# A change to a kernel

A Trainium2 kernel in raw Bass. Each change is traced through the code before it is run; then its result is given, and at the end why.

## The inputs

From the reference program:

~~~python
D_MODEL = 1024
BATCH = 1
SEQ = 256
DEPTH = 2
N_A_LAYERS = DEPTH // 2
N_B_LAYERS = DEPTH - N_A_LAYERS
N_DENSE = (DEPTH + 1) // 2
N_MOE = DEPTH // 2
HGRN_HEADS = 8
HGRN_HEAD_DIM = D_MODEL // HGRN_HEADS
HGRN_CHUNK = 64
NSA_HEADS = 16
NSA_KV_HEADS = 4
NSA_HPG = NSA_HEADS // NSA_KV_HEADS
NSA_HEAD_DIM = D_MODEL // NSA_HEADS
N_BRANCH = 3
CMP_BLOCK = 32
CMP_STRIDE = 16
CMP_HIDDEN = 256
SLC_BLOCK = 64
SLC_TOP = 16
WINDOW = 512
Q_BLOCK = 128
REL_BUCKETS = 32
REL_MAX_DIST = 2048
FFN_DIM = 2816
N_EXPERTS = 8
TOP_K = 2
EXPERT_DIM = 3584
NORM_EPS = 1e-6
NEG_INF = -1e30
FORCE_BONUS = 1e4
kernel_name = "hybrid_hgrn2_nsa_yoco_moe"
_drawn_inputs = setup_inputs
def setup_inputs(seed: int = 0) -> dict:
    key = jax.random.key(seed)
    ks = jax.random.split(key, 32)
    f32 = jnp.float32
    H, dh, G = NSA_HEADS, NSA_HEAD_DIM, NSA_KV_HEADS
    def nrm(k, shape, fan_in):
        return jax.random.normal(k, shape, f32) * fan_in ** -0.5
    def gain(k, shape):
        return 1.0 + 0.02 * jax.random.normal(k, shape, f32)
    return {
        'x': jax.random.normal(ks[0], (BATCH, SEQ, D_MODEL), f32),
        'norm_mix_g': gain(ks[1], (DEPTH, D_MODEL)),
        'norm_ffn_g': gain(ks[2], (DEPTH, D_MODEL)),
        'a_w_in': nrm(ks[3], (N_A_LAYERS, D_MODEL, 4 * D_MODEL), D_MODEL),
        'a_w_out': nrm(ks[4], (N_A_LAYERS, D_MODEL, D_MODEL), D_MODEL),
        'a_onorm_g': gain(ks[5], (N_A_LAYERS, HGRN_HEAD_DIM)),
        'lb_param': 0.1 * jax.random.normal(ks[6], (DEPTH, D_MODEL), f32),
        'kv_norm_g': gain(ks[7], (D_MODEL,)),
        'w_kv': nrm(ks[8], (D_MODEL, N_BRANCH * 2 * G * dh), D_MODEL),
        'k_norm_g': gain(ks[9], (N_BRANCH, dh)),
        'cmp_pos_k': 0.02 * jax.random.normal(ks[10], (CMP_BLOCK, dh), f32),
        'cmp_w1_k': nrm(ks[11], (CMP_BLOCK * dh, CMP_HIDDEN), CMP_BLOCK * dh),
        'cmp_w2_k': nrm(ks[12], (CMP_HIDDEN, dh), CMP_HIDDEN),
        'cmp_pos_v': 0.02 * jax.random.normal(ks[13], (CMP_BLOCK, dh), f32),
        'cmp_w1_v': nrm(ks[14], (CMP_BLOCK * dh, CMP_HIDDEN), CMP_BLOCK * dh),
        'cmp_w2_v': nrm(ks[15], (CMP_HIDDEN, dh), CMP_HIDDEN),
        'b_w_in': nrm(ks[16], (N_B_LAYERS, D_MODEL, H * dh + N_BRANCH * H), D_MODEL),
        'b_w_out': nrm(ks[17], (N_B_LAYERS, H * dh, D_MODEL), H * dh),
        'b_qnorm_g': gain(ks[18], (N_B_LAYERS, dh)),
        'rel_bias': 0.2 * jax.random.normal(ks[19], (REL_BUCKETS, H), f32),
        'ffn_w_gu': nrm(ks[20], (N_DENSE, D_MODEL, 2 * FFN_DIM), D_MODEL),
        'ffn_w_down': nrm(ks[21], (N_DENSE, FFN_DIM, D_MODEL), FFN_DIM),
        'moe_router': nrm(ks[22], (N_MOE, D_MODEL, N_EXPERTS), D_MODEL),
        'moe_w_gu': nrm(ks[23], (N_MOE, N_EXPERTS, D_MODEL, 2 * EXPERT_DIM), D_MODEL),
        'moe_w_down': nrm(ks[24], (N_MOE, N_EXPERTS, EXPERT_DIM, D_MODEL), EXPERT_DIM),
    }
def setup_inputs(seed=0):
    import zlib
    import numpy as np
    out = dict(_drawn_inputs(seed))
    spreads = {}
    factors = {'kv_norm_g': 5.87,
     'k_norm_g': 4.062,
     'cmp_pos_k': 22.76,
     'cmp_pos_v': 35.645,
     'b_qnorm_g': 3.703}
    for name, (base, spread) in spreads.items():
        noise = np.random.default_rng([zlib.crc32(name.encode()), seed]).standard_normal(out[name].shape)
        drawn = base * np.exp(spread * noise) if base else spread * noise
        out[name] = __import__('jax').numpy.asarray(drawn.astype(out[name].dtype))
    for name, factor in factors.items():
        out[name] = (out[name] * factor).astype(out[name].dtype)
    return out
~~~

## The kernel

This version passes the check below. Parts that the changes do not touch are left out, as marked.

~~~python
import math
from contextlib import ExitStack
import numpy as np
import concourse.bass as bass
from concourse import mybir
F32 = mybir.dt.float32
F32R = mybir.dt.float32r
I32 = mybir.dt.int32
U32 = mybir.dt.uint32
ALU = mybir.AluOpType
ACT = mybir.ActivationFunctionType
AX = mybir.AxisListType
P = 128
D = 1024
KC = D // P
T = 256
TT = T // P
BANKS = 8
RING, SLOT = 6, 2048
PAIRS = 3
# ... lines 21 to 30 left out
NEG = -1e30
E, ED = 8, 3584
EK = ED // P
# ... lines 34 to 40 stand in the diff
        if (kind == "dn" and j > 0) or (kind != "dn" and j < NPAIR)]
# ... lines 42 to 48 stand in the diff
    d = np.maximum(dist, 0)
    exact = BUCKETS // 2
    large = exact + (np.log(np.maximum(d, 1).astype(np.float32) / np.float32(exact))
                     / np.float32(math.log(MAXDIST / exact)) * np.float32(BUCKETS - exact)).astype(np.int32)
    return np.where(d < exact, d, np.minimum(large, BUCKETS - 1))
def constants():
    p = np.arange(P)
    c = {}
    c["ident"] = np.eye(P)
# ... lines 58 to 62 left out
    c["slots"] = np.tile(np.arange(TILE)[None, :], (P, 1))
# ... lines 64 to 88 left out
def job_table():
# ... lines 90 to 103 left out
    for tt in range(TT):
# ... lines 105 to 108 left out
    for tt in range(TT):
# ... lines 110 to 125 left out
    for tt in range(TT):
# ... lines 127 to 147 left out
    for tt in range(TT):
# ... lines 149 to 158 left out
    for b in range(4):
        job(("mixB", b))
# ... lines 161 to 168 left out
    for n in range(4):
        job(("htok", n), 2 + n)
    base, turns = list(used), {}
# ... lines 172 to 182 stand in the diff
    for b in range(2):
        inner(("y", b), 4 + b)
    for n in range(2):
        inner(("gather", n), 6 + n)
    per = [used[b] - base[b] for b in range(BANKS)]
    return jobs, base, turns, per
def stream_table():
    names = [(n, b) for n in ("f", "i", "g", "q", "mixA") for b in range(4)]
    for j in range(FFN // 256 + 1):
        if j < FFN // 256:
            names += [("ga", j), ("up", j)]
        if j:
            names += [("dn", j - 1)]
# ... lines 196 to 199 left out
    raw, pair, slots, pairs = {}, {}, [0] * RING, [0] * PAIRS
# ... lines 201 to 208 left out
def trunk(nc, ins, out):
    J, JBASE, JTURN, JPER = job_table()
    HALVES, RAW, RAW_BASE, PAIR, PAIR_BASE = stream_table()
    CPOS, CWIDTH = layout(constants())
    ctx = ExitStack()
    with ctx:
        def sb(name, shape, dt=F32):
            return ctx.enter_context(nc.sbuf_tensor(name, shape, dt))
        def sem(name):
            return ctx.enter_context(nc.semaphore(name))
# ... lines 219 to 223 left out
        with nc.sbuf_tensor("silu_g", [P, KC, T], F32) as silu_g:
            pass
        hid = sb("hid", [P, 2, 2, 512], F32R)
        hT = sb("hT", [P, KC, T])
        xn = sb("xn", [P, KC, T])
# ... lines 229 to 232 left out
        w_router = sb("w_router", [P, KC, E])
        w_gate = sb("w_gate", [P, KC, 3 * HB])
        w2 = sb("w2", [P, 2, 2, 2, DH])
        tb = sb("tb", [BUCKETS + 1, HB])
        AR = 15500
# ... lines 238 to 243 stand in the diff
        def area(at, *shape, parts=P):
            n = int(np.prod(shape))
            assert at + n <= AR, (at, n)
            v = arena[0:parts, at:at + n]
            if len(shape) == 1:
                return v
            letters = "abcd"[:len(shape)]
            return v.rearrange(f"p ({' '.join(letters)}) -> p {' '.join(letters)}",
                               **{x: s for x, s in zip(letters[1:], shape[1:])})
        x_in = area(0, TT, D)
        rows = area(2048, P)
        FG = area(0, KC, T)
        BC = area(2048, KC, T)
# ... lines 257 to 295 left out
        xtok = area(0, TT, D)
        acc = area(2048, TT, D)
        xg_hi = x_hi[:, 0:KC * TILE].rearrange("p (c t) -> p c t", c=KC)
        xg_lo = x_lo[:, 0:KC * TILE].rearrange("p (c t) -> p c t", c=KC)
        HM = area(4096, 2, 512)
# ... lines 301 to 317 stand in the diff
        prod = area(10642, ITEMS, TURNS * E)
        poscand = area(11026, TT, TURNS * E)
        route_f = area(11074, ITEMS)
        route = area(11090, 2 * ITEMS).bitcast(I32)
        lgT = area(11122, T, parts=E)
        bank_full = [sem(f"bank_full{b}") for b in range(BANKS)]
        bank_free = [sem(f"bank_free{b}") for b in range(BANKS)]
        slot_ready = [sem(f"slot_ready{s}") for s in range(RING)]
        x_loaded, const_loaded = sem("x_loaded"), sem("const_loaded")
        rows_loaded, small_loaded = sem("rows_loaded"), sem("small_loaded")
        onehot_loaded, ones_row = sem("onehot_loaded"), sem("ones_row")
        eps_set = sem("eps_set")
        hi_ready = [sem(f"hi_ready{m}") for m in range(PAIRS)]
        lo_ready = [sem(f"lo_ready{m}") for m in range(PAIRS)]
        half_used, w1_used = sem("half_used"), sem("w1_used")
        x_hi_ready, x_lo_ready, hid_hi, hid_lo = sem("x_hi_ready"), sem("x_lo_ready"), sem("hid_hi"), sem("hid_lo")
        squared, rstd_ready, xn_ready = sem("squared"), sem("rstd_ready"), sem("xn_ready")
        act_step, dve_step, pool_step = sem("act_step"), sem("dve_step"), sem("pool_step")
        lb_diff, lb_ready, fgate_ready = sem("lb_diff"), sem("lb_ready"), sem("fgate_ready")
        logf_ready, k_ready, cum_ready = sem("logf_ready"), sem("k_ready"), sem("cum_ready")
        mid_ready, end_ready = sem("mid_ready"), sem("end_ready")
        exp_qm, exp_km, exp_qs, exp_ke, dec_ready = [sem(n) for n in ("exp_qm", "exp_km", "exp_qs", "exp_ke", "dec_ready")]
        km_ready, ke_ready, am_zero = sem("km_ready"), sem("ke_ready"), sem("am_zero")
        state_used = sem("state_used")
        osq_ready, ors_ready, oa_ready = sem("osq_ready"), sem("ors_ready"), sem("oa_ready")
        down_used = sem("down_used")
        rows_out, bias_in, p2_ready = sem("rows_out"), sem("bias_in"), sem("p2_ready")
        xkv_ready, shifted, keys_copied, rc_ready = sem("xkv_ready"), sem("shifted"), sem("keys_copied"), sem("rc_ready")
        gelu_ready, sq_b, rs_b, norm_b, gates_ready = [sem(n) for n in ("gelu_ready", "sq_b", "rs_b", "norm_b", "gates_ready")]
        pc_shift, pc_exp, pc_ready = sem("pc_shift"), sem("pc_exp"), sem("pc_ready")
# ... lines 348 to 354 stand in the diff
            b, k = J[job]
            if k:
# ... lines 357 to 362 left out
        def evacuated(eng, job):
            b, k = J[job]
            eng.wait_ge(bank_free[b], k + 1)
        def halves_used(eng, name):
            if name[0] == "dn" and name[1] < FFN // 256 - 1:
# ... lines 368 to 385 left out
        def make_lo(eng, name):
            m, k = PAIR[name]
            eng.wait_ge(hi_ready[m], k + 1)
            eng.tensor_tensor(w_lo[:, m, :], ring[:, RAW[name][0], :], w_hi[:, m, :].bitcast(F32), ALU.subtract).then_inc(lo_ready[m], 1)
# ... lines 390 to 406 left out
        for m, (kind, j, half) in enumerate(ITEM):
# ... lines 408 to 420 left out
        def item_lo(eng, m, i):
            eng.wait_ge(hi_ready[m % PAIRS], pair_count(m, i) + 1)
            eng.tensor_tensor(w_lo[:, m % PAIRS, :], ring[:, m % RING, :], w_hi[:, m % PAIRS, :].bitcast(F32),
                              ALU.subtract).then_inc(lo_ready[m % PAIRS], 1)
        def item_refill_hi(eng, m, i):
            item_half_used(eng, m, i)
            n = m + PAIRS
            item_hi(eng, n % PER_ITEM, i + n // PER_ITEM)
# ... lines 429 to 434 stand in the diff
        def state_read(eng, c):
            if (c + 1) % (NCH // TT) == 0:
# ... lines 437 to 446 left out
        block = ctx.enter_context(nc.Block())
        @block.sync
        def _(sp):
            sp.dma_start(x_in, ins["x"][0].rearrange("(a p) d -> p a d", p=P)).then_inc(x_loaded, 16)
            w_in, w_out_a = ins["a_w_in"][0], ins["a_w_out"][0]
            gu, down = ins["ffn_w_gu"][0], ins["ffn_w_down"][0]
# ... lines 453 to 456 left out
            def slot_read(old):
                if old in PAIR:
                    sp.wait_ge(lo_ready[PAIR[old][0]], PAIR[old][1] + 1)
                elif old[1] % 2 == 0:
                    sp.wait_ge(w1_used, old[1] // 2 + 1)
                else:
                    filled(sp, ("hid", old[1] // 2))
            sp.wait_ge(rows_loaded, 16 * 11)
            for n, name in enumerate(HALVES):
# ... lines 466 to 469 left out
                kind, c = name
                by_cols = ring[:, s, :].rearrange("p (k n) -> p k n", k=KC)
                by_rows = ring[:, s, :].rearrange("p (k n) -> p k n", k=2)
                if kind in which:
                    sp.dma_start(by_cols, columns(w_in, which[kind] * D + 256 * c, 256)).then_inc(slot_ready[s], 16)
                elif kind == "mixA":
                    sp.dma_start(by_cols, columns(w_out_a, 256 * c, 256)).then_inc(slot_ready[s], 16)
                elif kind in ("ga", "up"):
                    at = (FFN if kind == "up" else 0) + 256 * c
                    sp.dma_start(by_cols, columns(gu, at, 256)).then_inc(slot_ready[s], 16)
                elif kind == "dn":
                    sp.dma_start(by_rows, down[256 * c:256 * c + 256, :].rearrange("(k p) n -> p k n", p=P)).then_inc(slot_ready[s], 16)
                elif kind in ("kv0", "k", "v"):
                    at = 512 * c + (256 if kind == "v" else 0) if kind != "kv0" else 256 * c
                    sp.dma_start(by_cols, columns(kv, at, 256)).then_inc(slot_ready[s], 16)
                elif kind == "qB":
                    sp.dma_start(by_cols, columns(w_b, 256 * c, 256)).then_inc(slot_ready[s], 16)
                elif kind == "w1":
                    w1 = ins["cmp_w1_k" if c < 2 else "cmp_w1_v"].rearrange("(a k p) n -> a p k n", a=2, p=P)
                    sp.dma_start(by_cols, w1[c % 2]).then_inc(slot_ready[s], 16)
                else:
                    sp.dma_start(by_cols, columns(w_out_b, 256 * c, 256)).then_inc(slot_ready[s], 16)
# ... lines 492 to 505 left out
            def after_dense(m, i):
# ... lines 507 to 509 left out
                else:
                    sp.wait_ge(lo_ready[(m - RING) % PAIRS], pair_count(m - RING, 0) + 1)
            def after_item(m, i):
                n, i = (m - RING, i) if m >= RING else (m - RING + PER_ITEM, i - 1)
                sp.wait_ge(lo_ready[n % PAIRS], pair_count(n, i) + 1)
            load_item(0, 0, after_dense)
            with sp.Fori(1, E) as i:
                load_item(i, i, after_item)
            sp.wait_ge(routed, 1)
            n_items = sp.value_load(route[0:1, ITEMS:ITEMS + 1], min_val=E, max_val=ITEMS - 1)
            with sp.If(n_items > E):
                with sp.Fori(E, n_items) as i:
                    e = sp.value_load(route[0:1, bass.ds(i, 1)], min_val=0, max_val=E - 1)
                    load_item(i, e, after_item)
            for m in range(PAIRS):
# ... lines 525 to 532 stand in the diff
        def _(pool):
            pool.memset(tb[BUCKETS:BUCKETS + 1, :], 1.0).then_inc(ones_row, 1)
            pool.wait_ge(ones_row, 1)
            for b in range(4):
# ... lines 537 to 539 left out
                pool.tensor_scalar(v, v, -1.0, 1.0, ALU.mult, ALU.add).then_inc(k_ready, 1)
            pool.wait_ge(k_ready, 4)
            for b in range(4):
                v = slice(2 * b, 2 * b + 2)
                pool.wait_ge(exp_km, b + 1)
                pool.tensor_tensor(KM[:, v, :], KM[:, v, :], FG[:, v, :], ALU.mult).then_inc(km_ready, 1)
                pool.wait_ge(exp_ke, b + 1)
                pool.tensor_tensor(KE[:, v, :], KE[:, v, :], FG[:, v, :], ALU.mult).then_inc(ke_ready, 1)
# ... lines 548 to 556 left out
            pool.dma_start(scratch.ap().rearrange("p h x -> h p x"),
                           biasrow[:, 0:row].unsqueeze(1).to_broadcast([HB, P, row])).then_inc(rows_out, 16)
            pool.wait_ge(rows_out, 16)
            pool.dma_start(BD, bass.AP(scratch, P - 1, [[HB * row - 1, P], [row, HB], [1, T]])).then_inc(bias_in, 16)
# ... lines 561 to 571 left out
                    v = [KT[x, br, :, :].rearrange("p (j r) t -> p r j t", r=2)[:, par, :, :] for x in (here, there)]
                    pool.dma_start(v[1], v[0]).then_inc(keys_copied, 16)
            for u, (tt, h) in enumerate(units):
# ... lines 575 to 584 stand in the diff
            act.activation(OT[:, 4 * j:4 * j + 4, P * tt:P * tt + P], ps[:, k, :].rearrange("p (c t) -> p c t", c=4),
                           ACT.Copy).then_inc(bank_free[k], 1)
        @block.scalar
        def _(act):
            steps = [0]
            def link(ins_):
                steps[0] += 1
                ins_.then_inc(act_step, 1)
                act.wait_ge(act_step, steps[0])
# ... lines 594 to 608 left out
            act.dma_start(w_gate[:, :, :], ins["b_w_in"][0].rearrange("(k p) n -> p k n", p=P)[:, :, D:D + 3 * HB]).then_inc(small_loaded, 16)
# ... lines 610 to 615 left out
            def norm_stats(s, sources, meanwhile=lambda: None):
                for b in range(4):
                    evacuated(act, (sources, b))
                    act.activation(xn[:, 2 * b:2 * b + 2, :], hT[:, 2 * b:2 * b + 2, :], ACT.Square).then_inc(squared, 1)
                meanwhile()
                b = filled(act, ("sum", s))
                act.activation(rstd[:, :], ps[:, b, 0:T], ACT.Ln, bias=eps[:, :], scale=1.0 / D).then_inc(bank_free[b], 1)
# ... lines 623 to 626 left out
            def norm_hi(s):
                for b in range(4):
                    act.wait_ge(xn_ready, KC * s + 2 * b + 2)
# ... lines 630 to 759 left out
            act.activation(KCT, ps[:, k, 0:G * NCMP], ACT.Copy).then_inc(bank_free[k], 1)
            k = filled(act, ("kcsum",))
            act.activation(kcsq, ps[:, k, 0:G * NCMP], ACT.Ln, bias=eps[:, :], scale=1.0 / DH).then_inc(bank_free[k], 1)
# ... lines 763 to 768 stand in the diff
                    act.wait_ge(row_max, s + 1)
                    for br in range(2):
# ... lines 771 to 801 left out
            act.activation(tw[:, :, 1:2], tw[:, :, 0:1], ACT.Sigmoid).then_inc(top_sig, 1)
            act.activation(tw[:, :, 2:3], tw[:, :, 0:1], ACT.Sigmoid, scale=-1.0).then_inc(top_sig, 1)
# ... lines 804 to 812 left out
            for n in range(4):
                k = filled(act, ("htok", n))
                act.activation(acc[:, n // 2, 512 * (n % 2):512 * (n % 2) + 512], ps[:, k, :], ACT.Copy).then_inc(bank_free[k], 1)
            act.wait_ge(counted, 1)
            n_items = act.value_load(route[0:1, ITEMS:ITEMS + 1], min_val=E, max_val=ITEMS - 1)
            with act.Fori(0, n_items) as i:
                def hidden_hi(j):
                    b, k = bank_count(("hT", j), i)
                    act.wait_ge(bank_full[b], k + 1)
                    if j >= 2:
                        item_half_used(act, ITEM.index(("dn", j - 2, 1)), i)
                    act.activation(hid[:, j % 2, 0, :], ps[:, b, :], ACT.Copy).then_inc(hid_hi, 1)
                for m, (kind, j, half) in enumerate(ITEM):
# ... lines 826 to 831 stand in the diff
                        b, k = bank_count(("gate", j), i)
                        act.wait_ge(bank_full[b], k + 1)
                        bu, ku = bank_count(("up", j - 2), i) if j >= 2 else bank_count(("up", NPAIR - 1 - j), i - 1)
# ... lines 835 to 838 left out
                    if kind == "dn" and j == NPAIR - 2:
                        if half == 0:
                            hidden_hi(NPAIR - 1)
                        b, k = bank_count(("gather", half), i)
# ... lines 843 to 845 left out
        def _(dve):
            steps = [0]
            def link(ins_):
                steps[0] += 1
                ins_.then_inc(dve_step, 1)
                dve.wait_ge(dve_step, steps[0])
            dve.memset(eps[:, :], EPS).then_inc(eps_set, 1)
            for b in range(4):
                k = filled(dve, ("xT", b))
                dve.tensor_copy(hT[:, 2 * b:2 * b + 2, :], ps[:, k, :].rearrange("p (c t) -> p c t", c=2)).then_inc(bank_free[k], 1)
# ... lines 856 to 858 left out
            dve.tensor_sub(lbs[:, 0, :], cols[:, ROW_LB:ROW_LB + KC], cols[:, ROW_LB + KC:ROW_LB + 2 * KC]).then_inc(lb_diff, 1)
            def normalise(s, dst, gain, ready):
                dve.wait_ge(rstd_ready, s + 1)
                for c in range(KC):
                    dve.scalar_tensor_tensor(dst[:, c, :], hT[:, c, :], cols[:, gain + c:gain + c + 1], rstd[:, :],
                                             ALU.mult, ALU.mult).then_inc(ready, 1)
            def x_lo_of(v):
                x_pieces[0] += 1
                dve.wait_ge(x_hi_ready, x_pieces[0])
                dve.tensor_tensor(x_lo[:, v[0]], v[1], x_hi[:, v[0]].bitcast(F32), ALU.subtract).then_inc(x_lo_ready, 1)
# ... lines 869 to 872 left out
            def normalise_input(s, gain):
                dve.wait_ge(rstd_ready, s + 1)
                for b in range(5):
                    if b < 4:
                        for c in (2 * b, 2 * b + 1):
                            dve.scalar_tensor_tensor(xn[:, c, :], hT[:, c, :], cols[:, gain + c:gain + c + 1], rstd[:, :],
                                                     ALU.mult, ALU.mult).then_inc(xn_ready, 1)
# ... lines 880 to 889 left out
            for h in range(HEADS_A):
                evacuated(dve, ("f", h // 2))
                dve.tensor_scalar(FG[:, h, :], FG[:, h, :], lbs[:, 2, h:h + 1], lbs[:, 1, h:h + 1], ALU.mult, ALU.add).then_inc(fgate_ready, 1)
# ... lines 893 to 898 left out
            for b in range(4):
                dve.wait_ge(logf_ready, b + 1)
                for h in (2 * b, 2 * b + 1):
                    dve.tensor_tensor_scan(BC[:, h, :], K("restart"), QM[:, h, :], 0.0, ALU.mult, ALU.add).then_inc(cum_ready, 1)
                dve.wait_ge(cum_ready, 2 * b + 2)
                v = slice(per * b, per * b + per)
                dve.tensor_sub(qm3[:, v, :], mids[:, v, :], mids[:, v, MID:MID + 1].to_broadcast([P, per, CH])).then_inc(mid_ready, 1)
                dve.tensor_sub(ke3[:, v, :], mids[:, v, CH - 1:CH].to_broadcast([P, per, CH]), mids[:, v, :]).then_inc(end_ready, 1)
# ... lines 907 to 909 left out
            for b in range(4):
# ... lines 911 to 916 left out
                dve.tensor_tensor(QS[:, v, :], QS[:, v, :], src, ALU.mult).then_inc(bank_free[k], 1)
# ... lines 918 to 950 left out
            for b in range(4):
                v = slice(2 * b, 2 * b + 2)
                dve.wait_ge(ors_ready, b + 1)
                dve.tensor_tensor(OA[:, v, :], OA[:, v, :], ORS[:, v, :], ALU.mult).then_inc(oa_ready, 1)
            input_lo(OA)
            def residual(name):
                for b in range(4):
                    k = filled(dve, (name, b))
                    v = hT[:, 2 * b:2 * b + 2, :]
                    dve.tensor_tensor(v, v, ps[:, k, :].rearrange("p (c t) -> p c t", c=2), ALU.add).then_inc(bank_free[k], 1)
# ... lines 961 to 966 left out
            for j in range(FFN // 256):
# ... lines 968 to 972 left out
                dve.tensor_tensor(HF[:, j % 2, :], SG[:, j % 2, :], ps[:, k, :], ALU.mult).then_inc(bank_free[k], 1)
                evacuated(dve, ("up", j))
                dve.wait_ge(hid_hi, j + 1)
                dve.tensor_tensor(hid[:, j % 2, 1, :], HF[:, j % 2, :], hid[:, j % 2, 0, :].bitcast(F32), ALU.subtract).then_inc(hid_lo, 1)
# ... lines 977 to 1006 left out
            for s in range(2):
                dve.wait_ge(shifted, 16 * 4 * (s + 1) if s == 1 else 16 * 8)
                for g in range(G):
# ... lines 1010 to 1012 left out
                    dve.tensor_tensor(RC[:, s, :, NCMP * g:NCMP * g + NCMP], src,
                                      cols[:, at:at + CMP // 2].unsqueeze(2).to_broadcast([P, CMP // 2, NCMP]),
                                      ALU.add).then_inc(rc_ready, 1)
            link(dve.tensor_scalar(cols[:, ROW_Q:ROW_Q + 1], cols[:, ROW_Q:ROW_Q + 1], DH ** -0.5, None, ALU.mult))
            for b in range(4):
# ... lines 1018 to 1020 left out
                dve.scalar_tensor_tensor(QT[:, v, :], QT[:, v, :], cols[:, ROW_Q:ROW_Q + 1], qsq[:, v, :], ALU.mult, ALU.mult).then_inc(norm_b, 1)
# ... lines 1022 to 1027 left out
            dve.scalar_tensor_tensor(KCT, KCT, cols[:, ROW_K:ROW_K + 1], kcsq, ALU.mult, ALU.mult).then_inc(norm_b, 1)
            evacuated(dve, ("gate",))
            refill(make_lo, dve, ("qB", 3))
            def cmp_scores(tt):
                pc = PC[:, tt, :, 0:NCMP]
                mx = PCS[:, 0, HB * tt:HB * tt + HB]
                for par in range(2):
                    k = filled(dve, ("LC", tt, par))
                    dve.tensor_tensor(pc.rearrange("p (n r) m -> p r n m", r=2)[:, par],
                                      ps[:, k, 0:HB // 2 * NCMP].rearrange("p (n m) -> p n m", m=NCMP),
                                      BCM[:, tt, :, :].rearrange("p m (n r) -> p r n m", r=2)[:, par],
                                      ALU.add).then_inc(bank_free[k], 1)
# ... lines 1040 to 1042 left out
                dve.tensor_sub(pc, pc, mx.unsqueeze(2).to_broadcast([P, HB, NCMP])).then_inc(pc_shift, 1)
            def cmp_weights(tt):
# ... lines 1045 to 1051 left out
                dve.tensor_tensor(pc, pc, wt.unsqueeze(2).to_broadcast([P, HB, NCMP]), ALU.mult).then_inc(pc_ready, 1)
            dve.wait_ge(bias_in, 16)
            for s in range(len(units) + 1):
                if s < len(units):
# ... lines 1056 to 1061 left out
                    dve.tensor_tensor(lb, ps[:, k, 0:2 * w].rearrange("p (b t) -> p b t", b=2),
                                      BD[:, h:h + 1, T - w:T].to_broadcast([P, 2, w]), ALU.add).then_inc(bank_free[k], 1)
                    evacuated(dve, ("L", s))
                    link(dve.reduce_max(RM[:, s, :], lb, AX.X))
                    dve.tensor_scalar(RM[:, s, :], RM[:, s, :], -1.0, None, ALU.mult).then_inc(row_max, 1)
# ... lines 1067 to 1076 left out
                if s >= 1:
# ... lines 1078 to 1080 left out
                    link(dve.reciprocal(RW[:, u, :], RS[:, u, :]))
                    dve.tensor_tensor(RW[:, u, :], RW[:, u, :], gates[:, tt, 3 * h + 1:3 * h + 3], ALU.mult).then_inc(weight_ready, 1)
# ... lines 1083 to 1088 stand in the diff
            dve.tensor_copy(lgT, ps[0:E, k, 0:T]).then_inc(bank_free[k], 1)
# ... lines 1090 to 1098 stand in the diff
            k = filled(dve, ("router",))
            dve.tensor_copy(lg, ps[:, k, 0:TT * E].rearrange("p (a e) -> p a e", a=TT)).then_inc(bank_free[k], 1)
            evacuated(dve, ("router",))
            for tt in range(TT):
                link(dve.max(top[:, tt, :], lg[:, tt, :]))
            for tt in range(TT):
                link(dve.max_index(topi[:, tt, :], top[:, tt, :], lg[:, tt, :]))
            link(dve.tensor_copy(topf, topi))
            link(dve.tensor_tensor(oh, K("experts").unsqueeze(1).unsqueeze(1).to_broadcast([P, TT, 2, E]),
                                   topf[:, :, 0:2].unsqueeze(3).to_broadcast([P, TT, 2, E]), ALU.is_equal))
            dve.tensor_tensor(mask, oh[:, :, 0, :], oh[:, :, 1, :], ALU.add).then_inc(mask_ready, 1)
            dve.tensor_tensor(tw[:, :, 0:1], top[:, :, 0:1], top[:, :, 1:2], ALU.subtract).then_inc(top_diff, 1)
# ... lines 1111 to 1114 left out
            link(dve.tensor_scalar(pos, pos, 1.0, None, ALU.subtract))
            dve.tensor_copy(cnt, ps[:, k, TT * E:TT * E + E]).then_inc(bank_free[k], 1)
            evacuated(dve, ("rank",))
            for tt in range(TT):
                dve.tensor_scalar(sel[:, tt, :], K("slots"), pos[:, tt, 0:1], None, ALU.is_equal).then_inc(sel_ready, 1)
            link(dve.memset(flag[:, 0:E], 1.0))
            for n in range(1, TURNS):
                link(dve.tensor_scalar(flag[:, E * n:E * n + E], cnt, float(TILE * n), None, ALU.is_gt))
            link(dve.tensor_tensor_scan(incl, K("ones")[:, 0:TURNS * E], flag, 0.0, ALU.mult, ALU.add))
            dve.tensor_copy(route[:, ITEMS:ITEMS + 1], incl[:, TURNS * E - 1:TURNS * E]).then_inc(counted, 1)
            for m in range(1, PAIRS):
                item_lo(dve, m, 0)
# ... lines 1127 to 1136 stand in the diff
            link(dve.tensor_scalar(pick, pick, -1.0, None, ALU.is_equal))
            link(dve.tensor_tensor(pick, pick, flag.unsqueeze(1).to_broadcast(wide), ALU.mult))
            def picked(dst, values):
                link(dve.tensor_tensor(prod, pick, values.unsqueeze(1).to_broadcast(wide), ALU.mult))
                link(dve.reduce_sum(dst, prod, AX.X))
            for tt in range(TT):
                c3 = poscand[:, tt, :].rearrange("p (n e) -> p n e", e=E)
# ... lines 1144 to 1168 stand in the diff
                    dve.tensor_tensor(hid[:, j % 2, 1, :], ps[:, b, :], hid[:, j % 2, 0, :].bitcast(F32), ALU.subtract).then_inc(bank_free[b], 1)
                for m, (kind, j, half) in enumerate(ITEM):
# ... lines 1171 to 1176 stand in the diff
                        hidden_lo(j - 1)
                    if kind == "up" and half == 1:
                        b, k = bank_count(("gate", j), i)
                        dve.wait_ge(bank_free[b], k + 1)
                        b, k = bank_count(("up", j), i)
                        dve.wait_ge(bank_full[b], k + 1)
# ... lines 1183 to 1210 stand in the diff
            def mm(o, w, x, start, stop, **kw):
                return pe.matmul(o, w, x, start=start, stop=stop, **kw)
            pe.wait_ge(const_loaded, 16)
            pe.wait_ge(x_loaded, 16)
            for n in range(4):
                b = free_bank(pe, ("xT", n))
                for c in range(2):
                    for tt in range(TT):
                        last = pe.transpose(ps[:, b, T * c + P * tt:T * c + P * tt + P],
                                            x_in[:, tt, P * (2 * n + c):P * (2 * n + c) + P], ident)
# ... lines 1221 to 1223 left out
            pe.transpose(ps[:, b, 0:ROWS], rows[0:ROWS, :], ident[0:ROWS, 0:ROWS]).then_inc(bank_full[b], 1)
# ... lines 1225 to 1325 left out
            for b4 in range(4):
                pe.wait_ge(osq_ready, 4)
                b = free_bank(pe, ("osum", b4))
                mm(ps[:, b, :], ones, OSQ[:, 2 * b4:2 * b4 + 2, :], True, True).then_inc(bank_full[b], 1)
# ... lines 1330 to 1333 left out
            def down(j):
# ... lines 1335 to 1357 left out
            mm(ps[0:HB, b, :], tb[:, :], OH[:, 0:2 * T], True, True).then_inc(bank_full[b], 1)
# ... lines 1359 to 1367 left out
            for br in (1, 2):
# ... lines 1369 to 1372 left out
                mm(ps[:, b, :], halves, ksq[br - 1], True, True).then_inc(bank_full[b], 1)
# ... lines 1374 to 1379 left out
            for n in range(4):
                evacuated(pe, ("qB", n))
                b = free_bank(pe, ("qsum", n))
                mm(ps[:, b, :], halves, qsq[:, 2 * n:2 * n + 2, :], True, True).then_inc(bank_full[b], 1)
# ... lines 1384 to 1406 left out
            mm(ps[:, b, 0:G * NCMP], halves, kcsq, True, True).then_inc(bank_full[b], 1)
# ... lines 1408 to 1482 left out
            for k in range(KC):
                pe.wait_ge(xn_ready, 4 * KC + k + 1)
# ... lines 1485 to 1501 left out
            mm(ps[:, b, 2 * E:3 * E], ones, mask[:, 1, :], False, True, skip_group_check=True).then_inc(bank_full[b], 1)
# ... lines 1503 to 1505 left out
            def gather(n):
                b = 6 + n
                for m in range(4):
                    d = 4 * n + m
                    for tt in range(TT):
                        last = mm(ps[:, b, TILE * m:TILE * m + TILE], xtok[:, tt, P * d:P * d + P], sel[:, tt, :], tt == 0, tt == TT - 1)
                last.then_inc(bank_full[b], 1)
            pe.wait_ge(sel_ready, 2)
            for n in range(2):
# ... lines 1515 to 1521 stand in the diff
                def free(name):
                    b, k = bank_count(name, i)
                    pe.wait_ge(bank_free[b], k)
                    return b
                def out_of_psum(name):
                    b, k = bank_count(name, i)
# ... lines 1528 to 1531 left out
                def low(m):
                    pe.wait_ge(lo_ready[m % PAIRS], pair_count(m, i) + 1)
# ... lines 1534 to 1542 stand in the diff
                    for c in range(4):
                        last = pe.transpose(ps[:, b, P * c:P * c + P], HM[:, j % 2, P * c:P * c + P], ident)
                    last.then_inc(bank_full[b], 1)
                for m, (kind, j, half) in enumerate(ITEM):
                    if kind == "dn":
                        wh = high(m)
                        if half == 0:
                            out_of_psum(("hT", j))
                            if j == 0:
                                for n in range(2):
                                    free(("y", n))
                        for c in (2 * half, 2 * half + 1):
                            for part in range(2):
                                for n in range(2):
                                    b = JTURN[("y", n)][0]
                                    at = D * (c % 2) + 512 * n
                                    mm(ps[:, b, :], hid[:, j % 2, part, P * c:P * c + P], wh[:, at:at + 512],
                                       j == 0 and c == 0 and part == 0, False)
                        wl = low(m)
                        for c in (2 * half, 2 * half + 1):
                            for n in range(2):
                                b = JTURN[("y", n)][0]
                                at = D * (c % 2) + 512 * n
                                final = j == NPAIR - 1 and c == 3
                                last = mm(ps[:, b, :], hid[:, j % 2, 0, P * c:P * c + P], wl[:, at:at + 512], False, final)
                                if final:
# ... lines 1569 to 1583 stand in the diff
                        continue
                    wh = high(m)
                    b = free((kind, j)) if half == 0 else JTURN[(kind, j)][0]
                    for k in range(4):
                        for part, x in enumerate((xg_hi, xg_lo)):
                            mm(ps[:, b, :], x[:, 4 * half + k, :], wh[:, 512 * k:512 * k + 512], half == 0 and k == 0 and part == 0, False)
                    wl = low(m)
                    for k in range(4):
                        last = mm(ps[:, b, :], xg_hi[:, 4 * half + k, :], wl[:, 512 * k:512 * k + 512], False, half == 1 and k == 3)
# ... lines 1593 to 1610 stand in the diff
    import concourse.bacc as _bacc
    from concourse import mybir as _mybir
    from concourse.bass_utils import run_bass_kernel_spmd as _run
# ... lines 1614 to 1618 left out
    for name, a in given.items():
        arrays[f"in_{name}"] = a
        ins[name] = nc.dram_tensor(f"in_{name}", a.shape, _mybir.dt.from_np(a.dtype), kind="ExternalInput").ap()
    out = nc.dram_tensor("out", _OUT, _mybir.dt.from_np(_np.dtype("float32")), kind="ExternalOutput").ap()
# ... lines 1623 to 1625 left out
~~~

## The check

Each version is built for the chip and then run in the instruction-level simulator with its race detector on. The run must end, and the outputs must be finite and agree with the reference within bounds. A version can fail by a data race, a semaphore race, a deadlock, NaN or inf, wrong values, a read of memory that it has not written, or a refusal by the build. The simulator fills memory that was never written with NaN and refuses most reads of bytes that still belong to an earlier tile. The race detector takes semaphore waits and drains, with what follows from them, as order. Queue order serves between TensorE's matmuls and transposes, except in the row-tile case below; on another engine it does not order a compute instruction's write after an earlier compute instruction's read, whatever the distance. It also counts as data races, when nothing orders them, two engines on one PSUM bank and 32-partition quadrant, reads included; two matmuls from different row tiles of one tiling mode into one bank and quadrant; and two Pool instructions in which different Q7 cores both read or both write the same 16 partitions, the cores being counted from each operand's start partition. A wait on an engine's compute instruction covers its earlier compute instructions. Most reads of SBUF or PSUM bytes last written under another tensor's name are refused, padding included.

## Change 1, to the kernel above

~~~diff
--- before.py
+++ after.py
@@ -34,7 +34,7 @@
 TILE = 128
 TURNS = -(-T // TILE)
 ITEMS = 16
-assert E + 2 * T // TILE < ITEMS
+assert E + 2 * T // TILE < ITEMS and TURNS == 2
 NPAIR = ED // 512
 NDOWN = ED // 512
 ITEM = [(kind, j, half) for j in range(NPAIR + 1) for kind in ("gate", "up", "dn") for half in range(2)
@@ -42,7 +42,7 @@
 ITEM = [(kind, j - 1 if kind == "dn" else j, half) for kind, j, half in ITEM]
 PER_ITEM = len(ITEM)
 LAG = 3
-GT_AFTER = NPAIR // 2
+NEXT_AT = NPAIR // 2
 assert PER_ITEM % RING == 0 and PER_ITEM % PAIRS == 0 and NPAIR % 2 == 1
 EPS = 1e-6
 def bucket(dist):
@@ -172,11 +172,7 @@
     def inner(name, bank):
         turns[name] = (bank, used[bank] - base[bank])
         used[bank] += 1
-    for n in range(4):
-        inner(("scatter", n), 6 + n % 2)
     for j in range(NPAIR):
-        if j == GT_AFTER + 1:
-            inner(("GT",), 6)
         inner(("gate", j), 2 * (j % 2))
         inner(("up", j), 2 * (j % 2) + 1)
         inner(("hT", j), 7 - j % 2)
@@ -238,6 +234,8 @@
         arena = sb("arena", [P, AR])
         ps = ctx.enter_context(nc.psum_tensor("ps", [P, BANKS, 512], F32))
         scratch = nc.dram_tensor("bias_rows", (P, HB, T + P), F32, kind="Internal")
+        rows_set = ctx.enter_context(nc.semaphore("rows_set"))
+        item_rows = nc.dram_tensor("item_rows", (E + 2 * T // TILE, TILE, D), F32, kind="Internal")
         def K(name):
             at, n = CPOS[name]
             return const[:, at:at + n]
@@ -301,17 +299,21 @@
         SU = area(5120, 2, 512)
         yt = area(6144, D)
         sel = area(7168, TT, TILE)
-        selg = area(7424, TT, TILE)
-        gt = area(7680, T)
-        table = area(9984, ITEMS, 4)
-        cur = area(10048, 4)
+        picked_rows = [[area(2048 * a * 2 + D * tt, D) for a in range(2)] for tt in range(TT)]
+        at_row, row_hit = area(7424, TT, E), area(7440, TT, 2, E)
+        first_row, second_row = area(7472, E), area(7480, E)
+        spare = area(7500, 1)
+        row_f = area(7488, TT, 2)
+        row_at = area(7492, TT, 2).bitcast(U32)
+        table = area(9984, ITEMS, TT)
+        cur = area(10048, TT)
         lg = area(10052, TT, E)
         top = area(10068, TT, 8)
         topi = area(10084, TT, 8).bitcast(U32)
         topf = area(10100, TT, 8)
         tw = area(10116, TT, 3)
         oh = area(10122, TT, 2, E)
-        mask, gmat, pos = area(10154, TT, E), area(10170, TT, E), area(10186, TT, E)
+        mask, pos = area(10154, TT, E), area(10186, TT, E)
         cnt = area(10202, E)
         flag, incl = area(10210, TURNS * E), area(10234, TURNS * E)
         pick = area(10258, ITEMS, TURNS * E)
@@ -348,7 +350,7 @@
         row_max, exp_done, weight_ready, p_ready, pv_done = [sem(n) for n in ("row_max", "exp_done", "weight_ready", "p_ready", "pv_done")]
         top_diff, top_sig, mask_ready = sem("top_diff"), sem("top_sig"), sem("mask_ready")
         counted, routed = sem("counted"), sem("routed")
-        zeroed = sem("zeroed")
+        row_index, rows_kept, rows_free, rows_back, combined = sem("row_index"), sem("rows_kept"), sem("rows_free"), [sem(f"rows_back{n}") for n in range(2 * TT)], sem("combined")
         cur_ready, sel_ready, xg_hi_ready, h_ready = [sem(n) for n in ("cur_ready", "sel_ready", "xg_hi_ready", "h_ready")]
         stored = sem("stored")
         def free_bank(eng, job):
@@ -429,6 +431,8 @@
         def item_refill_lo(eng, m, i):
             n = m + PAIRS
             item_lo(eng, n % PER_ITEM, i + n // PER_ITEM)
+        def kept(eng, i):
+            eng.wait_ge(rows_free, i + 1)
         def bank_count(name, i):
             b, k = JTURN[name]
             return b, JBASE[b] + k + i * JPER[b]
@@ -525,8 +529,7 @@
                 after_item(m, n_items)
                 sp.dma_start(ring[:, m, 0:16], e_gu[0, 0:P, 0:16]).then_inc(slot_ready[m], 16)
             for tt in range(TT):
-                b, k = bank_count(("scatter", 2 * tt + 1), n_items)
-                sp.wait_ge(bank_free[b], k + 1)
+                sp.wait_ge(combined, tt + 1)
                 sp.dma_start(out[0, P * tt:P * tt + P, :], acc[:, tt, :]).then_inc(stored, 16)
             sp.wait_ge(stored, 16 * TT)
         @block.gpsimd
@@ -575,10 +578,23 @@
                 pool.wait_ge(weight_ready, u + 1)
                 v = LB[:, u % (LAG + 1), 1, 0:P * (tt + 1)]
                 pool.tensor_scalar(v, v, RW[:, u, 1:2], None, ALU.mult).then_inc(p2_ready, 1)
-            evacuated(pool, ("mixB", 3))
-            pool.memset(yt, 0.0).then_inc(zeroed, 1)
-            pool.wait_ge(zeroed, 1)
-            pool.memset(gt, 0.0).then_inc(zeroed, 1)
+            pool.wait_ge(counted, 1)
+            pool.memset(spare, 0.0).then_inc(rows_free, 1)
+            pool.wait_ge(rows_free, 1)
+            n_items = pool.value_load(route[0:1, ITEMS:ITEMS + 1], min_val=E, max_val=E + 2 * T // TILE)
+            with pool.Fori(0, n_items) as i:
+                for n in range(2):
+                    b, k = bank_count(("y", n), i)
+                    pool.wait_ge(bank_free[b], k + 1)
+                pool.dma_start(item_rows.ap()[bass.ds(i, 1)].rearrange("o p d -> p (o d)"), yt).then_inc(rows_kept, 16)
+                pool.wait_ge(rows_kept, i * 16 + 16)
+                pool.tensor_tensor(spare, spare, spare, ALU.add).then_inc(rows_free, 1)
+            pool.wait_ge(row_index, 1)
+            everything = item_rows.ap().rearrange("i p d -> (i p) d")
+            for tt in range(TT):
+                for a in range(2):
+                    pool.indirect_dma_start(picked_rows[tt][a], None, everything,
+                                            bass.IndirectOffsetOnAxis(row_at[:, tt, a:a + 1], 0)).then_inc(rows_back[2 * tt + a], 16)
         def heads_out(act, n):
             k = filled(act, ("OT", n))
             tt, j = n // 2, n % 2
@@ -763,6 +779,9 @@
             evacuated(act, ("kcsum",))
             act.activation(kcsq, kcsq, ACT.Exp, scale=-0.5).then_inc(rs_b, 1)
             refill(make_hi, act, ("qB", 3))
+            evacuated(act, ("down", 3))
+            for n in range(2 * T // TILE):
+                act.dma_start(item_rows.ap()[E + n], hT[:, 0:KC // 2, :].rearrange("p c t -> p (c t)")).then_inc(rows_set, 16)
             for s in range(len(units) + LAG):
                 if s < len(units):
                     w = P * (units[s][0] + 1)
@@ -826,6 +845,7 @@
                     if m == PER_ITEM - 1:
                         b, k = bank_count(("y", 1), i)
                         act.wait_ge(bank_full[b], k + 1)
+                        kept(act, i)
                         act.activation(yt[:, 512:D], ps[:, b, :], ACT.Copy).then_inc(bank_free[b], 1)
                     item_refill_hi(act, m, i)
                     if kind == "gate" and half == 1:
@@ -1083,6 +1103,7 @@
             for n in range(4):
                 evacuated(dve, ("OT", n))
             input_lo(OT)
+            dve.wait_ge(rows_set, 16 * (2 * T // TILE))
             residual("mixB")
             normalise(3, xn, ROW_FFN + KC, xn_ready)
             k = filled(dve, ("logits",))
@@ -1090,9 +1111,8 @@
             item_lo(dve, 0, 0)
             def choose(at):
                 dve.tensor_copy(cur, at).then_inc(cur_ready, 1)
-            def one_hot(v, tt, *gate):
-                dve.tensor_scalar(v[:, tt, :], K("slots"), cur[:, tt:tt + 1], gate[0] if gate else None, ALU.is_equal,
-                                  *([ALU.mult] if gate else [])).then_inc(sel_ready, 1)
+            def one_hot(v, tt):
+                dve.tensor_scalar(v[:, tt, :], K("slots"), cur[:, tt:tt + 1], None, ALU.is_equal).then_inc(sel_ready, 1)
             def gathered_lo(n):
                 dve.tensor_tensor(xg_lo[:, 4 * n:4 * n + 4, :], ps[:, 6 + n, :].rearrange("p (c t) -> p c t", c=4),
                                   xg_hi[:, 4 * n:4 * n + 4, :].bitcast(F32), ALU.subtract).then_inc(bank_free[6 + n], 1)
@@ -1127,10 +1147,6 @@
             for n in range(2):
                 dve.wait_ge(xg_hi_ready, n + 1)
                 gathered_lo(n)
-            for tt in range(TT):
-                dve.wait_ge(top_sig, 2)
-                link(dve.tensor_scalar(gmat[:, tt, :], oh[:, tt, 0, :], tw[:, tt, 1:2], None, ALU.mult))
-                link(dve.scalar_tensor_tensor(gmat[:, tt, :], oh[:, tt, 1, :], tw[:, tt, 2:3], gmat[:, tt, :], ALU.mult, ALU.add))
             wide = [P, ITEMS, TURNS * E]
             items3 = K("items").rearrange("p (i c) -> p i c", i=ITEMS)
             link(dve.tensor_tensor(pick, items3, incl.unsqueeze(1).to_broadcast(wide), ALU.subtract))
@@ -1144,25 +1160,24 @@
                 link(dve.tensor_tensor(c3, pos[:, tt:tt + 1, :].to_broadcast([P, TURNS, E]),
                                        K("cand_at").rearrange("p (n e) -> p n e", e=E), ALU.subtract))
                 picked(table[:, :, tt], poscand[:, tt, :])
-            for tt in range(TT):
-                c3 = poscand[:, tt, :].rearrange("p (n e) -> p n e", e=E)
-                link(dve.tensor_copy(c3, gmat[:, tt:tt + 1, :].to_broadcast([P, TURNS, E])))
-                picked(table[:, :, TT + tt], poscand[:, tt, :])
             picked(route_f, K("cand_e"))
             dve.tensor_copy(route[:, 0:ITEMS], route_f).then_inc(routed, 1)
-            choose(table[:, 0, :])
-            dve.wait_ge(cur_ready, 1)
+            link(dve.tensor_scalar(first_row, incl[:, 0:E], float(TILE), -float(TILE), ALU.mult, ALU.add))
+            link(dve.tensor_scalar(second_row, incl[:, E:2 * E], float(TILE), -2.0 * TILE, ALU.mult, ALU.add))
+            link(dve.tensor_tensor(second_row, second_row, first_row, ALU.subtract))
+            link(dve.tensor_scalar(at_row, pos, float(TILE), None, ALU.is_ge))
+            link(dve.tensor_tensor(at_row, at_row, second_row.unsqueeze(1).to_broadcast([P, TT, E]), ALU.mult))
+            link(dve.tensor_tensor(at_row, at_row, first_row.unsqueeze(1).to_broadcast([P, TT, E]), ALU.add))
+            link(dve.tensor_tensor(at_row, at_row, pos, ALU.add))
+            link(dve.tensor_tensor(row_hit, oh, at_row.unsqueeze(2).to_broadcast([P, TT, 2, E]), ALU.mult))
+            link(dve.reduce_sum(row_f, row_hit, AX.X))
+            dve.tensor_copy(row_at, row_f).then_inc(row_index, 1)
             for n in range(4):
                 evacuated(dve, ("htok", n))
             dve.wait_ge(counted, 1)
             dve.wait_ge(routed, 1)
             n_items = dve.value_load(route[0:1, ITEMS:ITEMS + 1], min_val=E, max_val=ITEMS - 1)
             with dve.Fori(0, n_items) as i:
-                def added(n, i):
-                    b, k = bank_count(("scatter", n), i)
-                    dve.wait_ge(bank_full[b], k + 1)
-                    v = acc[:, n // 2, 512 * (n % 2):512 * (n % 2) + 512]
-                    dve.tensor_tensor(v, v, ps[:, b, :], ALU.add).then_inc(bank_free[b], 1)
                 def hidden_lo(j):
                     b, k = bank_count(("hT", j), i)
                     dve.wait_ge(hid_hi, FFN // 256 + i * NPAIR + j + 1)
@@ -1171,6 +1186,7 @@
                     if m == PER_ITEM - 1:
                         b, k = bank_count(("y", 0), i)
                         dve.wait_ge(bank_full[b], k + 1)
+                        kept(dve, i)
                         dve.tensor_copy(yt[:, 0:512], ps[:, b, :]).then_inc(bank_free[b], 1)
                     item_refill_lo(dve, m, i)
                     if kind == "gate" and half == 1 and j:
@@ -1183,28 +1199,29 @@
                         bh, kh = bank_count(("hT", j - 2), i) if j >= 2 else bank_count(("hT", NPAIR - 1 - j), i - 1)
                         dve.wait_ge(bank_full[bh], kh + 1)
                         dve.tensor_tensor(HM[:, j % 2, :], SU[:, j % 2, :], ps[:, b, :], ALU.mult).then_inc(bank_free[b], 1)
-                    if kind != "dn" and j == 0 and half == 1:
-                        for n in range(2):
-                            added(2 * (kind == "up") + n, i)
-                    if kind == "up" and j == GT_AFTER and half == 1:
-                        for tt in range(TT):
-                            one_hot(selg, tt, cur[:, TT + tt:TT + tt + 1])
-                        dve.wait_ge(sel_ready, i * 4 + 4)
+                    if kind == "up" and j == NEXT_AT and half == 1:
+                        dve.wait_ge(sel_ready, i * TT + TT)
                         choose(table[:, bass.ds(i + 1, 1), :].rearrange("p o n -> p (o n)"))
-                        dve.wait_ge(cur_ready, i + 2)
+                        dve.wait_ge(cur_ready, i + 1)
                         for tt in range(TT):
                             one_hot(sel, tt)
-                    if kind == "dn" and j == GT_AFTER and half == 1:
-                        b, k = bank_count(("GT",), i)
-                        dve.wait_ge(bank_full[b], k + 1)
-                        dve.tensor_copy(gt, ps[:, b, 0:T]).then_inc(bank_free[b], 1)
                     if kind == "dn" and j == NPAIR - 2:
                         if half == 0:
                             hidden_lo(NPAIR - 1)
                         dve.wait_ge(xg_hi_ready, 2 * i + half + 3)
                         gathered_lo(half)
-            for n in range(4):
-                added(n, n_items)
+            dve.wait_ge(top_sig, 2)
+            for tt in range(TT):
+                for a in range(2):
+                    dve.wait_ge(rows_back[2 * tt + a], 16)
+                    if a:
+                        dve.wait_ge(dve_step, steps[0])
+                    last = dve.scalar_tensor_tensor(acc[:, tt, :], picked_rows[tt][a], tw[:, tt, a + 1:a + 2], acc[:, tt, :], ALU.mult, ALU.add)
+                    if a == 0:
+                        steps[0] += 1
+                        last.then_inc(dve_step, 1)
+                    else:
+                        last.then_inc(combined, 1)
         @block.tensor
         def _(pe):
             ident, ones, halves = K("ident"), K("ones"), K("halves")
@@ -1515,7 +1532,6 @@
                 free_bank(pe, ("gather", n))
                 gather(n)
             to_tokens("htok", hT)
-            pe.wait_ge(zeroed, 2)
             pe.wait_ge(counted, 1)
             n_items = pe.value_load(route[0:1, ITEMS:ITEMS + 1], min_val=E, max_val=ITEMS - 1)
             with pe.Fori(0, n_items) as i:
@@ -1534,9 +1550,6 @@
                     return w_lo[:, m % PAIRS, :]
                 for n in range(2):
                     pe.wait_ge(bank_free[6 + n], JBASE[6 + n] + i * JPER[6 + n])
-                def scatter(n):
-                    b = free(("scatter", n))
-                    mm(ps[:, b, :], gt[:, P * (n // 2):P * (n // 2) + P], yt[:, 512 * (n % 2):512 * (n % 2) + 512], True, True).then_inc(bank_full[b], 1)
                 def turned_hidden(j):
                     out_of_psum(("up", j))
                     b = free(("hT", j))
@@ -1569,15 +1582,9 @@
                                     last.then_inc(bank_full[b], 1)
                         if m in ALONE:
                             last.then_inc(half_used, 1)
-                        if j == GT_AFTER and half == 1:
-                            pe.wait_ge(sel_ready, i * 4 + 4)
-                            b = free(("GT",))
-                            for tt in range(TT):
-                                last = pe.transpose(ps[0:TILE, b, P * tt:P * tt + P], selg[:, tt, :], ident)
-                            last.then_inc(bank_full[b], 1)
                         if j == NPAIR - 2 and half == 0:
                             turned_hidden(NPAIR - 1)
-                            pe.wait_ge(sel_ready, i * 4 + 6)
+                            pe.wait_ge(sel_ready, i * TT + 2 * TT)
                         if j == NPAIR - 2:
                             free(("gather", half))
                             gather(half)
@@ -1593,18 +1600,6 @@
                     last.then_inc(half_used if half == 0 else bank_full[b], 1)
                     if kind == "gate" and half == 1 and j:
                         turned_hidden(j - 1)
-                    if j == 0 and half == 1:
-                        if kind == "gate":
-                            pe.wait_ge(bank_free[4], JBASE[4] + i * JPER[4])
-                            pe.wait_ge(bank_free[5], JBASE[5] + i * JPER[5])
-                        for n in range(2):
-                            scatter(2 * (kind == "up") + n)
-            for n in range(2):
-                pe.wait_ge(bank_free[4 + n], JBASE[4 + n] + n_items * JPER[4 + n])
-            for n in range(4):
-                b, k = bank_count(("scatter", n), n_items)
-                pe.wait_ge(bank_free[b], k)
-                mm(ps[:, b, :], gt[:, P * (n // 2):P * (n // 2) + P], yt[:, 512 * (n % 2):512 * (n % 2) + 512], True, True).then_inc(bank_full[b], 1)
 _OUT = (1, T, D)
 def kernel(**inputs):
     import numpy as _np
~~~

### Trace

1. The hunks, in order.
- The assert gains `TURNS == 2`; `GT_AFTER` becomes `NEXT_AT`.
- `job_table` drops the scatter jobs (banks 6, 7) and GT (bank 6).
- New semaphore `rows_set`; new DRAM `item_rows` (12, 128, 1024).
- Arena: `selg`, `gt`, `gmat` go. `picked_rows`, `at_row`, `row_hit`, `first_row`, `second_row`, `spare`, `row_f`, `row_at` arrive. `table` and `cur` become two wide.
- Semaphores: `zeroed` goes; `row_index`, `rows_kept`, `rows_free`, `rows_back`, `combined` arrive.
- SP stores on `combined`.
- Pool stores `yt` per item, then runs four indirect gathers.
- ACT fills `item_rows[8..11]` from `hT` and waits `kept`.
- DVE waits `rows_set`, computes row indices, drops scatter adds, combines at the end.
- PE drops scatter, GT and `zeroed`.

2. Arena sizes. `picked_rows[tt][a]` starts at 4096a + 1024tt: a=0 gives 0 and 1024 (`xtok`, 0..2047); a=1 gives 4096 and 5120 (`HM`, and `SU` at 5120..6143). `yt` is 6144..7167, `sel` 7168..7423, `at_row` 7424..7439, `row_hit` 7440..7471, `first_row` 7472..7479, `second_row` 7480..7487, `row_f` 7488..7491, `row_at` 7492..7495, `spare` 7500. `table` is 9984..10015 and `cur` 10048..10049. No two overlap, and 7680 to 7935 (`gt`) becomes free.

3. Bank turns. With scatter gone, banks 6 and 7 carry hT jobs and gather n on 6+n. hT j uses 7 - j%2; NPAIR is 7, so bank 7 has j=0,2,4,6 and bank 6 has j=1,3,5. PE's order is hT 0..6, then gather 0, gather 1, since `turned_hidden(NPAIR - 1)` precedes `gather(half)` at half 0. That matches. JPER is 5 on bank 7 and 4 on bank 6. At the top, PE waits bank_free[6+n] >= JBASE + i*JPER, which also covers evacuation of the earlier gathers. Banks 4 and 5 hold y once per item.

4. `sel_ready` counts. Before the loop: 2. Item i at NEXT_AT=3: DVE waits 2i+2, chooses, and two `one_hot` calls bring 2i+4. PE waits `i * TT + 2 * TT` = 2i+4, so trip 0 needs 4 and trip 7 needs 18. `cur_ready`: the pre-loop `choose` is gone, so trip 0 gives 1 and the wait `i + 1` is 1. Is the old `sel` still being read? The gather for item i ended before trip i began on PE, and the DVE at ("up",3,1) has waited for bank_full of up 3, later on PE than that gather. `choose` overwrites `cur` after DVE's own `one_hot` of the previous trip; `sel_ready` >= 2i+2 covers that. `table` index i+1 is at most 12 <= 15.

5. Is `cur`'s first source ordered? `table` is written by `picked` through `link`, with waits. Closed. `spare` at 7500 lies in the arena; the Pool memset precedes its read, with `rows_free` >= 1 between.

6. Pool loop semaphores. Initially `rows_free` = 1. Trip i: y banks freed (both halves of `yt` written), DMA, wait rows_kept 16(i+1), then `tensor_tensor` raises `rows_free` to i+2. ACT and DVE wait `i + 1` before writing `yt` in trip i: trip 0 needs 1, trip 1 needs 2. The spare add of trip i reads the previous add's output at the same address. Are consecutive adds ordered? Between them Pool waits `bank_free` >= k+1 of trip i+1, which comes after ACT's and DVE's `kept`, a wait on `rows_free` = i+2. So the order follows transitively. Both inputs and output are the same single 4-byte element per partition; each core takes its own partitions. Same-element in-place is ordinary.

7. Values in `spare`: 0+0, finite. The memset write at 7500 over earlier arena use: `pool.wait_ge(counted, 1)` comes late. What used 7500 earlier? Old `selg` sat at 7424..7679 and was written by DVE in the loop; the first-half occupants are phase A/B areas in left-out lines. `counted` follows the DVE rank chain, after `mixB`, PE logits and `xn`; `sel` at 7168 is written by DVE at that same phase, and formerly Pool zeroed `yt` and `gt` there after mixB. `counted` is later still.

8. Does `counted` order the Pool `value_load`? `route[ITEMS]` is written with `counted`. `min_val=E, max_val=12`, where other engines use 15. Items number at most 8 first turns plus 8 second turns: flag[0:8] is always 1, and second turns need cnt > 128, with 512 assignments in total and cnt at most 256, so at most three. n_items <= 11. `item_rows` has 12. Bounded.

9. The row index. `incl` is an inclusive scan over 16 flags: for e in turn 0, incl = e+1, so first_row = 128e. Second turn: incl = 8 + rank, second_row = 128*incl - 256. An expert in position pos >= 128 goes to item incl-1, row pos-128: 128(incl-1) + pos - 128 = 128*incl - 256 + pos. Correct. first_row + pos covers pos < 128. `pos` holds what: `tensor_scalar(pos, pos, 1.0, subtract)`; before it left-out lines. `sel` compares pos[:, tt, 0:1] to slots, so unrouted tokens need a sentinel or a masked pos such as -1. For chosen experts pos is the count; `oh` selects only those in `row_hit`. Unselected: times 0, finite. Sums are exact below 2^24. `row_f` reduces X over E of [P,TT,2,E] to [P,TT,2].

10. Does anything change `pos` between? The printed `c3` reads it only. `top_sig` tw[1] is sigmoid(top0-top1), tw[2] its complement; a=0 uses tw[1], a=1 uses tw[2], matching the former `gmat`.

11. Are `at_row` regions 7424..7495 in use by anyone else? `first_row` is written by DVE after `routed`. `hid` is separate. `xg` lies elsewhere. Prior occupants were free by then, as step 7.

12. Indirect gather. Does `item_rows` get fully written? Items 0..n_items-1 have all 128 rows stored from `yt`. Rows with empty slots: gathered columns are zero, y zero, finite. ACT's presets cover items 8..11 so that unwritten ones hold finite data. The presets' writes and Pool's later writes to items 8+: `rows_set` = 64 is waited on by DVE before `residual("mixB")`, upstream of `counted`. Ordered. The preset reads `hT[:, 0:4, :]` after evacuated("down",3); residual mixB writes hT after `rows_set`. Each ACT DMA moves 4096 B per partition. Is every `hT` write covered? `residual("down")` takes b in order on DVE, and a wait on its increment covers earlier ones. Bank numbers differ by b, but engine order covers.

13. Pool gathers wait only `row_index` after the loop. They write 0..2047 (`xtok`), 4096..6143 (`HM`, `SU`). Are all readers done? The last item's last store waited bank_free y, which follows bank_full y: PE's last matmuls, covering PE's transposes of HM and all gathers from `xtok`, including the extra gather for item n_items, which sits at dn NPAIR-2, before dn NPAIR-1. `SU` written by ACT, read by DVE before HM. Each earlier than y. DVE's wait via y 0 also. Closed. `xtok` writer ACT in htok-like phase, long before.

14. Final store ordering: item_rows writes waited on by rows_kept before the gathers. `row_at` U32 offsets written by DVE tensor_copy from f32; waited. DMA reads of `row_at` by Pool fine. `picked_rows` is [P, D], source (1536,1024), offset axis 0: one row per partition.

15. Combine: DVE a=0, writes acc tt with `dve_step`; a=1 waits `dve_step` at steps[0]. `steps[0]` counts links made outside `Fori`; any link inside would be counted wrong, but no loop line printed uses it. `acc` initial: htok evacuated waits earlier. ACT wrote acc, closed. `combined` 1, 2 for tt 0, 1; SP waits and stores. tt=0 a=1 is covered.

16. Could the Fori on Pool use registers or block `kept`? ACT in trip 1's `kept` needs Pool's trip-0 add, which needs ACT and DVE writes of trip 0. No cycle. `rows_free` has one incrementing engine, and waiters are monotone. PE at trip i+1 needs y banks free before dn 0; `yt` copied late, then frees; no cycle. Is DVE's/ACT's `yt` write before `item_refill`: ACT blocks on `kept`, whose DMA runs long before.

17. The `rows_kept` counter: single DMA at a time. `rows_set`: four DMAs share one semaphore, waited only at full 64. `rows_back` is one per gather. `rows_kept` register expression `i * 16 + 16` is a wait on an expression, as elsewhere.

18. Semaphore budget: the 256 on the core, of which some are reserved; added 1+4+4 with one removed. Names visible plus left-out stay near 130. The arrays' order: `area(7500, 1)` returns [P,1]; `picked_rows` [P,1024].

19. Forecast: no fault met. The riskiest access is the gather into `xtok`/`HM`/`SU`, closed by `pool.wait_ge(bank_free[b], k + 1)` on both y banks in the last trip. Residual doubt lies in unseen lines on `pos` and on the form of the indirect gather.

Verdict before the run: it passes the check (chance of passing: 73 in 100).

### Result

The version passed the check.

## Why change 1 passed

A near version deadlocked:

~~~text
DeadlockException: Deadlock detected!
simulate(): machine quiescent with 8 timeline(s) still parked — deadlock:
  Core 0: PL waits for DVE, DVE waits for PL.
  The program has branches, so an instruction said to be still to come may never run.
  Core 0: PL is stuck at I-1060 (RegisterAlu, just before kernel.py:586): bank_free4 (Sem112) is 23 and must be >= 24. DVE I-3634 (TensorCopy, kernel.py:1181) would add 1, but DVE is stuck at it.
  Core 0: DVE is stuck at I-3634 (TensorCopy, kernel.py:1181): rows_kept (Sem194) is 0 and must be >= 16. PL I-1066 (DMACopy, kernel.py:586) would add 16, but comes 2 instructions after I-1060, where PL is stuck.
[cut]
~~~

From that version to this one (the hunks that bear on the fault; 3 others are left out):

~~~diff
--- before.py
+++ after.py
@@ -302,4 +303,5 @@
         at_row, row_hit = area(7424, TT, E), area(7440, TT, 2, E)
         first_row, second_row = area(7472, E), area(7480, E)
+        spare = area(7500, 1)
         row_f = area(7488, TT, 2)
         row_at = area(7492, TT, 2).bitcast(U32)
@@ -349,5 +351,5 @@
         top_diff, top_sig, mask_ready = sem("top_diff"), sem("top_sig"), sem("mask_ready")
         counted, routed = sem("counted"), sem("routed")
-        row_index, rows_kept, rows_back, combined = sem("row_index"), sem("rows_kept"), [sem(f"rows_back{n}") for n in range(2 * TT)], sem("combined")
+        row_index, rows_kept, rows_free, rows_back, combined = sem("row_index"), sem("rows_kept"), sem("rows_free"), [sem(f"rows_back{n}") for n in range(2 * TT)], sem("combined")
         cur_ready, sel_ready, xg_hi_ready, h_ready = [sem(n) for n in ("cur_ready", "sel_ready", "xg_hi_ready", "h_ready")]
         stored = sem("stored")
@@ -431,5 +433,5 @@
             item_lo(eng, n % PER_ITEM, i + n // PER_ITEM)
         def kept(eng, i):
-            eng.wait_ge(rows_kept, i * 16 + 16)
+            eng.wait_ge(rows_free, i + 1)
         def bank_count(name, i):
             b, k = JTURN[name]
@@ -578,6 +580,7 @@
                 pool.tensor_scalar(v, v, RW[:, u, 1:2], None, ALU.mult).then_inc(p2_ready, 1)
             pool.wait_ge(counted, 1)
-            pool.wait_ge(row_index, 1)
-            n_items = pool.value_load(route[0:1, ITEMS:ITEMS + 1], min_val=E, max_val=ITEMS - 1)
+            pool.memset(spare, 0.0).then_inc(rows_free, 1)
+            pool.wait_ge(rows_free, 1)
+            n_items = pool.value_load(route[0:1, ITEMS:ITEMS + 1], min_val=E, max_val=E + 2 * T // TILE)
             with pool.Fori(0, n_items) as i:
                 for n in range(2):
@@ -585,5 +588,7 @@
                     pool.wait_ge(bank_free[b], k + 1)
                 pool.dma_start(item_rows.ap()[bass.ds(i, 1)].rearrange("o p d -> p (o d)"), yt).then_inc(rows_kept, 16)
-            pool.wait_ge(rows_kept, n_items * 16)
+                pool.wait_ge(rows_kept, i * 16 + 16)
+                pool.tensor_tensor(spare, spare, spare, ALU.add).then_inc(rows_free, 1)
+            pool.wait_ge(row_index, 1)
             everything = item_rows.ap().rearrange("i p d -> (i p) d")
             for tt in range(TT):
~~~

The place most open to breakage is the handshake over `yt`. Pool may store `yt` only after ACT and DVE fill it, and they may refill it only after the store has landed.

In trip i, ACT and DVE call `kept`, which is now `eng.wait_ge(rows_free, i + 1)`, before the copy that raises `bank_free` for bank 5 or 4. Pool waits on both banks before its DMA. The credit that starts this is `pool.memset(spare, 0.0).then_inc(rows_free, 1)`: trip 0 needs 1 and has it. After `pool.wait_ge(rows_kept, i * 16 + 16)`, the add on `spare` raises `rows_free` to i + 2, exactly what trip i + 1 asks, so `yt` is not overwritten while the DMA reads it.

The near version's `kept` waited for `rows_kept` at `i * 16 + 16`, the store of the same trip. Its message shows that: DVE's TensorCopy, which would raise `bank_free4` from 23 to 24, is stuck because `rows_kept` is 0 and must be 16, while Pool waits for that 24 before the DMA that would add 16.

The rule comes from the code and the message: where a loop fills a buffer once per trip, a reuse wait ahead of that write must name the previous trip's release, and trip 0 must find it met without its own write, here by one credit given before the loop.

The trace in hindsight. Steps 6 and 16 decided it: the memset gives `rows_free` 1 before trip 0, each add gives i + 2, and trip 1's `kept` depends only on trip 0's store.

No step that the verdict rests on is false.

The bound of 11 items, the row arithmetic (128e, and 128·incl − 256 + pos) and the `sel_ready` counts of 4 and 18 recount correctly. Step 7 (earlier occupants of 7500), step 9 (`pos` before the subtraction), step 12 (`residual("down")`) and step 13 (writers of `xtok` and `SU`) rested on left-out lines. The "near 130" semaphores of step 18 was a guess, and too high: the names in the printed code come to 107, so the conclusion that the semaphores suffice stands.

The pass settles, for the simulator, the doubts about `pos` and the form of the indirect gather. Chip behaviour was not run.

To carry over. When a loop hands one buffer, filled once per trip, from writers to a storing engine, evaluate the writers' reuse wait ahead of the write for trip 0: it must be met without trip 0's own write, for instance by a credit before the loop or by a target of zero, and in trip i by the release of trip i − 1, never by the store that needs this trip's write.
